# A change to a kernel

A Trainium2 kernel in raw Bass. Each change is traced through the code before it is run; then its result is given, and at the end why.

## The inputs

From the reference program:

~~~python
D_MODEL = 1024
BATCH = 1
SEQ = 256
DEPTH = 2
N_EVEN = (DEPTH + 1) // 2
N_ODD = DEPTH // 2
EPS = 1e-6
GRID_W = 64
MEM_LEN = 256
MEM_HEADS = 4
MEM_HEAD_DIM = 64
MEM_WIDTH = MEM_HEADS * MEM_HEAD_DIM
NA_HEADS = 12
NA_HEAD_DIM = 64
NA_WIDTH = NA_HEADS * NA_HEAD_DIM
NA_WIN_ROWS = 8
NA_WIN_COLS = 16
NA_QBLOCK = 16
NA_BAND = 32
GLA_HEADS = 4
GLA_DK = 96
GLA_DV = 192
GLA_KW = GLA_HEADS * GLA_DK
GLA_VW = GLA_HEADS * GLA_DV
GLA_GATE_RANK = 16
GLA_GATE_NORM = 16.0
GLA_CHUNK = 64
D_FF = 2816
N_EXPERTS = 8
TOP_K = 2
D_FF_EXPERT = 3584
MOE_BLOCK = 256
MIX_WIDTH = NA_WIDTH + MEM_WIDTH
EVEN_IN = 3 * NA_WIDTH + MEM_WIDTH
ODD_IN = 2 * GLA_KW + 2 * GLA_VW + 2 * GLA_GATE_RANK + MEM_WIDTH
kernel_name = "hybrid_natten_gla_moe_encoder"
_drawn_inputs = setup_inputs
def setup_inputs(seed: int = 0) -> dict:
    key = jax.random.key(seed)
    ks = iter(jax.random.split(key, 32))
    D = D_MODEL
    def nrm(shape, scale):
        return scale * jax.random.normal(next(ks), shape, jnp.float32)
    def gain(shape):
        return 1.0 + nrm(shape, 0.02)
    return {
        "x": nrm((BATCH, SEQ, D), 1.0),
        "mem": nrm((BATCH, MEM_LEN, D), 1.0),
        "even_norm1": gain((N_EVEN, D)),
        "even_w_in": nrm((N_EVEN, D, EVEN_IN), D ** -0.5),
        "even_rpb": nrm((N_EVEN, NA_HEADS, 2 * NA_WIN_ROWS - 1, 2 * NA_WIN_COLS - 1), 0.2),
        "even_w_out": nrm((N_EVEN, MIX_WIDTH, D), MIX_WIDTH ** -0.5),
        "even_norm2": gain((N_EVEN, D)),
        "even_w_gate": nrm((N_EVEN, D, D_FF), D ** -0.5),
        "even_w_up": nrm((N_EVEN, D, D_FF), D ** -0.5),
        "even_w_down": nrm((N_EVEN, D_FF, D), D_FF ** -0.5),
        "odd_norm1": gain((N_ODD, D)),
        "odd_w_in": nrm((N_ODD, D, ODD_IN), D ** -0.5),
        "odd_w_gk_fwd": nrm((N_ODD, GLA_GATE_RANK, GLA_KW), GLA_GATE_RANK ** -0.5),
        "odd_b_gk_fwd": nrm((N_ODD, GLA_KW), 0.1),
        "odd_w_gk_bwd": nrm((N_ODD, GLA_GATE_RANK, GLA_KW), GLA_GATE_RANK ** -0.5),
        "odd_b_gk_bwd": nrm((N_ODD, GLA_KW), 0.1),
        "odd_g_norm": gain((N_ODD, GLA_DV)),
        "odd_w_out": nrm((N_ODD, MIX_WIDTH, D), MIX_WIDTH ** -0.5),
        "odd_norm2": gain((N_ODD, D)),
        "odd_w_router": nrm((N_ODD, D, N_EXPERTS), D ** -0.5),
        "odd_w_gate": nrm((N_ODD, N_EXPERTS, D, D_FF_EXPERT), D ** -0.5),
        "odd_w_up": nrm((N_ODD, N_EXPERTS, D, D_FF_EXPERT), D ** -0.5),
        "odd_w_down": nrm((N_ODD, N_EXPERTS, D_FF_EXPERT, D), D_FF_EXPERT ** -0.5),
        "mem_norm": gain((D,)),
        "w_mem_kv": nrm((D, 2 * MEM_WIDTH), D ** -0.5),
        "final_norm": gain((D,)),
    }
def setup_inputs(seed=0):
    import zlib
    import numpy as np
    out = dict(_drawn_inputs(seed))
    spreads = {}
    factors = {'even_norm1': 2.964,
     'odd_b_gk_fwd': 17.678,
     'mem_norm': 8.0,
     'final_norm': 21.973,
     'even_norm2': 5.982,
     'odd_w_gk_fwd': 7.024,
     'odd_w_gk_bwd': 8.0,
     'odd_b_gk_bwd': 8.0,
     'odd_g_norm': 59.508,
     'odd_norm2': 8.0,
     'odd_norm1': 2.762}
    for name, (base, spread) in spreads.items():
        noise = np.random.default_rng([zlib.crc32(name.encode()), seed]).standard_normal(out[name].shape)
        drawn = base * np.exp(spread * noise) if base else spread * noise
        out[name] = __import__('jax').numpy.asarray(drawn.astype(out[name].dtype))
    for name, factor in factors.items():
        out[name] = (out[name] * factor).astype(out[name].dtype)
    return out
~~~

## The kernel

This version passes the check below. Parts that the changes do not touch are left out, as marked.

~~~python
from contextlib import ExitStack
import concourse.bass as bass
from concourse import mybir
ALU = mybir.AluOpType
ACT = mybir.ActivationFunctionType
F32 = mybir.dt.float32
F32R = mybir.dt.float32r
I32 = mybir.dt.int32
U32 = mybir.dt.uint32
AX_X = mybir.AxisListType.X
P = 128
D = 1024
T = 256
TT = T // P
KD = D // P
# ... lines 16 to 30 left out
E = 8
# ... lines 32 to 47 left out
MAX_UNITS = E + 3
UCOLS = MAX_UNITS + 1
# ... lines 50 to 86 left out
def shape_constants(np):
# ... lines 88 to 97 left out
    put("ident", (i == j) * 1.0)
# ... lines 99 to 121 left out
def build(nc, col, tables, shifts, x, mem, gains, rpb, gate_aug, g_norm, router, mem_kv, even_in, even_out,
          even_gate, even_up, even_down, odd_in, odd_out, exp_gate, exp_up, exp_down, out):
    with ExitStack() as ctx:
        def sb(name, shape, dt=F32):
            return ctx.enter_context(nc.sbuf_tensor(name, shape, dt))
        def sem(name):
            return ctx.enter_context(nc.semaphore(name))
        ps = ctx.enter_context(nc.psum_tensor("ps", [P, 8, 512], F32))
        raw = sb("raw", [P, RAW, SLOT])
        w_hi = sb("w_hi", [P, CUT, SLOT], F32R)
        w_lo = sb("w_lo", [P, CUT, SLOT], F32R)
        h = sb("h", [P, TT, D])
        xn = sb("xn", [P, TT, D])
        xt_hi = sb("xt_hi", [P, KD, T], F32R)
        xt_lo = sb("xt_lo", [P, KD, T], F32R)
        hT_hi = sb("hT_hi", [P, 2, 512], F32R)
        hT_lo = sb("hT_lo", [P, 2, 512], F32R)
        gain = sb("gain", [P, D])
        EARLY = P + GRID_W
        cst = sb("cst", [P, max(a + n for a, n in col.values())])
        mkT = sb("mkT", [P, 2, T])
        mv = sb("mv", [P, 2, 256])
        ss = sb("ss", [P, 6 * TT, 2])
        rstd = sb("rstd", [P, 6 * TT])
        gain_of = sb("gain_of", [P, 5 * KD])
        mhalf = sb("mhalf", [P, 8])
        stat = sb("stat", [P, 20, 2, 3])
        gnb = gain[:, 0:DV]
        pick_w = sb("pick_w", [P, TT, 2])
        spare_row = sb("spare_row", [P, 1])
# ... lines 152 to 159 stand in the diff
        states = sb("states", [P, 2, 3, DV])
        ARENA = 13464
        rt_sb = states[:].rearrange("p d k n -> p (d k n)")[:, 0:KD * E].rearrange("p (k e) -> p k e", k=KD)
        with nc.sbuf_tensor("memT", [P, 2, KD, T], F32R) as memT:
            memT_hi, memT_lo = memT[:, 0], memT[:, 1]
        arena = sb("arena", [P, ARENA])
        top = [0]
        def take(n):
            a = top[0]
            top[0] += n
            assert top[0] <= ARENA, top[0]
            return arena[:, a:a + n]
        def const(name, rows=P):
            a, n = col[name]
            return cst[0:rows, a:a + n]
        ident, iota = const("ident"), const("iota")
        v0 = take(TT * 768).rearrange("p (t n) -> p t n", t=TT)
        s_a = take(2 * 2 * T).rearrange("p (b t m) -> p b t m", b=2, t=2)
        pT_a = take(2 * 2 * T).rearrange("p (b j q) -> p b j q", b=2, j=2)
        take(2 * KD * T - top[0])
        mem_at = top[0]
        bias = take(NA_HEADS * NDR * GRID_W).rearrange("p (x c) -> p x c", c=GRID_W)
        gain_rows = arena[0:5 * KD, mem_at:mem_at + P]
        qkT = take(14 * T).rearrange("p (i t) -> p i t", t=T)
        rp_a = take(NA_HEADS * RPB_R).rearrange("p (h r) -> p h r", r=RPB_R)
        shift = take(SHIFT_W)
# ... lines 186 to 189 left out
        qg = take(GH * T).rearrange("p (h t) -> p h t", h=GH)
        kg = take(GH * T).rearrange("p (h t) -> p h t", h=GH)
        v1 = take(TT * VW).rearrange("p (t n) -> p t n", t=TT)
        sg = take(TT * VW).rearrange("p (t n) -> p t n", t=TT)
        qm1 = take(2 * T).rearrange("p (i t) -> p i t", i=2)
        glog = take(2 * TT * KW).rearrange("p (d t n) -> p d t n", d=2, t=TT)
        kdt = glog
        bt = take(2 * GH * T).rearrange("p (d x) -> p d x", d=2)
        qe_at = top[0]
        qe = take(2 * GH * T).rearrange("p (d x) -> p d x", d=2)
        ke_at = top[0]
        ke = take(2 * GH * T).rearrange("p (d x) -> p d x", d=2)
        blast = take(2 * GH * NCH).rearrange("p (d n) -> p d n", d=2)
        decay = take(2 * GH * NCH).rearrange("p (d n) -> p d n", d=2)
        gss = take(3 * 2 * GH).rearrange("p (x n) -> p x n", x=3)
# ... lines 205 to 210 left out
        gk_w = take(2 * KW)
        zT = take(T)
# ... lines 213 to 217 left out
        silu_sb = take(2 * 512).rearrange("p (b n) -> p b n", b=2)
        hid = take(2 * 512).rearrange("p (b n) -> p b n", b=2)
        pick = take(TT * P).rearrange("p (t s) -> p t s", t=TT)
        u_slot = take(TT * UCOLS).rearrange("p (t u) -> p t u", t=TT)
        u_wt = take(TT * UCOLS).rearrange("p (t u) -> p t u", t=TT)
        unit_f = take(4)
# ... lines 224 to 226 left out
        gx_hi, gx_lo = xt_hi[:, :, 0:P], xt_lo[:, :, 0:P]
# ... lines 228 to 238 left out
            return ps[0:DK, 6 - 2 * d:8 - 2 * d, :].rearrange("p b (n c) -> p (b n) c", c=CH)
        def mixed(pair, p):
            return pair[0][:, p, :] if p < 4 else pair[1][:, (p - 4) // 2, T * (p % 2):T * (p % 2 + 1)]
        def out0_ps(c, t):
            return ps[:, (0, 1, 6, 7)[2 * c + t], :]
        def o_ps(i, t):
            return ps[:, 6 + i % 2, DV * t:DV * (t + 1)]
        def out_ps(first_bank, c, t):
            return ps[:, 4 + (first_bank + 2 * c + t) % 4, :]
        top[0] = r_at
        def by_expert():
            return take(TT * E).rearrange("p (t e) -> p t e", t=TT)
        r_logit, r_cand, r_one1, r_one2, r_rest, r_mask = (by_expert() for _ in range(6))
        r_m1, r_m2, r_idx, r_gap, r_gap_exp, r_w1, r_w2 = (take(TT) for _ in range(7))
        r_over, r_number = take(E), take(E)
# ... lines 254 to 260 stand in the diff
            return ps[0:DK, bank, DV * place:DV * (place + 1)]
        landed = [sem(f"landed_{r}") for r in range(RAW)]
        moe_land = [sem(f"moe_land_{q}") for q in range(MOE_SEMS)]
        hi_ready, lo_ready, slot_done = sem("hi_ready"), sem("lo_ready"), sem("slot_done")
        tables_in, rpb_in, mem_in, x_in, gain_in, gains_in, early_in = (
            sem("tables_in"), sem("rpb_in"), sem("mem_in"), sem("x_in"), sem("gain_in"), sem("gains_in"), sem("early_in"))
        gnorm_in, router_in, gate_w_in, stored = (
            sem("gnorm_in"), sem("router_in"), sem("gate_w_in"), sem("stored"))
        half_ready, zT_ones, at_zeroed = sem("half_ready"), sem("zT_ones"), sem("at_zeroed")
        sumsq_ready, eps_added, rstd_ready, gains_turned, gains_ready, xn_gained = (
            sem("sumsq_ready"), sem("eps_added"), sem("rstd_ready"), sem("gains_turned"), sem("gains_ready"),
            sem("xn_gained"))
        xn_ready = [sem(f"xn_ready_{t}") for t in range(TT)]
        turned, xt_hi_ready, xt_lo_ready = sem("turned"), sem("xt_hi_ready"), sem("xt_lo_ready")
        kv_copied_a, kv_copied_v = sem("kv_copied_a"), sem("kv_copied_v")
        rp_zeroed, rp_parts, bias_mm, bias_ready = sem("rp_zeroed"), sem("rp_parts"), sem("bias_mm"), sem("bias_ready")
        in0_copied_a, in0_copied_v = sem("in0_copied_a"), sem("in0_copied_v")
        scores_done, scores_max, probs_exp, probs_ready, probs_turned, probsT_ready, heads_done = (
            sem("scores_done"), sem("scores_max"), sem("probs_exp"), sem("probs_ready"),
            sem("probs_turned"), sem("probsT_ready"), sem("heads_done"))
        mix_hi, mix_lo, out_bank, out_added = sem("mix_hi"), sem("mix_lo"), sem("out_bank"), sem("out_added")
        ff_silu, ff_hid, ff_hi, ff_lo, ff_bank, ff_added = (
            sem("ff_silu"), sem("ff_hid"), sem("ff_hi"), sem("ff_lo"), sem("ff_bank"), sem("ff_added"))
        in1_copied_a, in1_copied_v = sem("in1_copied_a"), sem("in1_copied_v")
        gk_zeroed, zT_ready, gate_done, gate_abs, gate_exp, gate_ln, gate_ready = (
            sem("gk_zeroed"), sem("zT_ready"), sem("gate_done"), sem("gate_abs"), sem("gate_exp"),
            sem("gate_ln"), sem("gate_ready"))
        cum_done, blast_ready, decay_ready, exps_done, diff_ready, qk_ready = (
            sem("cum_done"), sem("blast_ready"), sem("decay_ready"),
            sem("exps_done"), sem("diff_ready"), sem("qk_ready"))
        kd_exp, kd_ready, kd_turned, kdt_ready = (
            sem("kd_exp"), sem("kd_ready"), sem("kd_turned"), sem("kdt_ready"))
        state_done, states_ready, at_done, at_ready, o_done, o_squared, o_ms, o_rstd, o_ready = (
            sem("state_done"), sem("states_ready"), sem("at_done"), sem("at_ready"), sem("o_done"),
            sem("o_squared"), sem("o_ms"), sem("o_rstd"), sem("o_ready"))
# ... lines 296 to 303 stand in the diff
        pick_ready, slots_counted, slot_part, gathered, gx_hi_ready, gx_lo_ready = (
            sem("pick_ready"), sem("slots_counted"), sem("slot_part"), sem("gathered"),
            sem("gx_hi_ready"), sem("gx_lo_ready"))
        y_half, y_ready, slot_known, h_kept, pool_turn2 = (
            sem("y_half"), sem("y_ready"), sem("slot_known"), sem("h_kept"), sem("pool_turn2"))
        pool_turn, rows_kept, rows_counted, rows_known, rows_in = (
            sem("pool_turn"), sem("rows_kept"), sem("rows_counted"), sem("rows_known"), sem("rows_in"))
        h_back = [sem(f"h_back_{t}") for t in range(TT)]
        kp = "(k p) n -> p k n"
        block = ctx.enter_context(nc.Block())
        @block.sync
        def _(sp):
            def put(n, src):
                if n >= RAW:
                    sp.wait_ge(lo_ready, n - RAW + 1)
                k, width = src.shape[1], src.shape[2]
# ... lines 320 to 338 left out
            sp.dma_start(rt_sb[:], router.rearrange(kp, p=P)).then_inc(router_in, 16)
# ... lines 340 to 363 left out
            def expert_loads(base, e, count=UNIT_SLOTS, first_unit=False):
# ... lines 365 to 373 left out
                for j in range(count):
# ... lines 375 to 383 left out
                    for i, (_, dst) in enumerate(pieces):
                        sp.dma_start(dst.rearrange("p (k n) -> p k n", k=k),
                                     src[j][:, k * i:k * (i + 1), :]).then_inc(moe_land[j % MOE_SEMS], 16)
            expert_loads(0, 0, first_unit=True)
            with sp.Fori(1, E) as u:
                expert_loads(u * UNIT_SLOTS, u)
            sp.wait_ge(units_ready, 1)
            n_more = sp.value_load(unit_i[0:1, 0:1], min_val=0, max_val=3)
            for i in range(MAX_UNITS - E):
                with sp.If(n_more > i):
                    e = sp.value_load(unit_i[0:1, 1 + i:2 + i], min_val=0, max_val=E - 1)
                    expert_loads((E + i) * UNIT_SLOTS, e)
            expert_loads((n_more + E) * UNIT_SLOTS, 0, count=CUT - 1)
            sp.wait_ge(xn_gained, 2 * TT)
            next_gain(5)
            sp.wait_ge(h_kept, (n_more + E) * 16 + 16 * (TT + 1))
# ... lines 400 to 406 left out
        def _(act):
# ... lines 408 to 423 left out
            def mean_squares(i, src, pieces):
                for t, n in pieces:
                    cols = slice(512 * n, 512 * (n + 1))
                    act.activation(xn[:, t, cols], src[:, t, cols], ACT.Square, scale=float(D) ** -0.5,
                                   accum_out=ss[:, TT * i + t, n:n + 1]).then_inc(sumsq_ready, 1)
            def turned_high(i):
                for b in range(4):
                    act.wait_ge(turned, 4 * i + b + 1)
                    for k in (2 * b, 2 * b + 1):
                        ins = act.activation((memT_hi if i == 0 else xt_hi)[:, k, :],
                                             ps[:, b, T * (k % 2):T * (k % 2 + 1)], ACT.Copy,
                                             scale=gain_of[:, KD * i + k:KD * i + k + 1])
# ... lines 436 to 460 left out
            def mixed_high(m):
                act.wait_ge(heads_done, 2 * m + 2)
                act.activation(mixed((xt_hi, hT_hi), PAIRS0[m]), ps[:, 5, 0:T], ACT.Copy).then_inc(mix_hi, 1)
# ... lines 464 to 477 left out
            def in0_copy(b):
# ... lines 479 to 481 left out
                if c < 3:
                    dst, src = qkT[:, 4 * c:4 * c + 2, :], src.rearrange("p (i t) -> p i t", i=2)
                elif c == 3:
                    dst = v0[:, 0, 0:512]
                else:
                    dst, src = v0[:, :, 512:768], src.rearrange("p (t n) -> p t n", t=TT)
                act.activation(dst, src, ACT.Copy, scale=float(HEAD) ** -0.5 if c < 2 else 1.0).then_inc(in0_copied_a, 1)
# ... lines 489 to 547 left out
            act.activation(qm1.rearrange("p i t -> p (i t)"), ps[:, 5, :], ACT.Copy,
                           scale=float(HEAD) ** -0.5).then_inc(in1_copied_a, 1)
            products(I_Q + 1)
            act.activation(qg[0:DK, 0:2, :], pair_of(qg, 0), ACT.Copy, scale=float(DK) ** -0.5).then_inc(in1_copied_a, 1)
# ... lines 552 to 567 left out
            for d in range(2):
                for dst, sign in ((qe, 1.0), (ke, -1.0)):
                    act.activation(dst[0:DK, d].rearrange("p (n c) -> p n c", c=CH), cum_ps(d), ACT.Exp,
# ... lines 571 to 615 left out
            def heads_high(b):
                act.wait_ge(o_turned, b + 1)
                act.activation(xt_hi[:, 2 * b:2 * b + 2, :],
# ... lines 619 to 633 left out
            act.wait_ge(gap_ready, 1)
            act.activation(r_gap_exp, r_gap, ACT.Exp).then_inc(gap_exp, 1)
# ... lines 636 to 642 left out
            act.wait_ge(units_ready, 1)
            n_more = act.value_load(unit_i[0:1, 0:1], min_val=0, max_val=3)
            with act.Fori(0, n_more + E) as u:
# ... lines 646 to 691 left out
        def _(pool):
# ... lines 693 to 713 left out
            for i in range(GH):
                pool.wait_ge(o_squared, TT * (i + 1))
                k = slice(TT * i, TT * (i + 1))
                pool.tensor_scalar(gss[:, 1, k], gss[:, 0, k], 1.0 / DV, EPS, ALU.mult, ALU.add).then_inc(o_ms, 1)
# ... lines 718 to 735 left out
            pool.wait_ge(units_ready, 1)
            n_more = pool.value_load(unit_i[0:1, 0:1], min_val=0, max_val=3)
            with pool.Fori(0, n_more + E) as u:
                pool.wait_ge(rows_known, u + 1)
                pool.tensor_tensor(mhalf[:, 4:5], mhalf[:, 0:1], mhalf[:, 1:2], ALU.add).then_inc(pool_turn, 1)
# ... lines 741 to 745 left out
                pool.tensor_tensor(mhalf[:, 5:6], mhalf[:, 0:1], mhalf[:, 1:2], ALU.add).then_inc(pool_turn2, 1)
                pool.wait_ge(h_kept, 16 * (TT + 1))
                nc.gpsimd.indirect_dma_start(h_rows[:, :], bass.IndirectOffsetOnAxis(ap=row_to[:, 0:1], axis=0),
                                             y_rows, None, compute_op=ALU.add).then_inc(h_kept, 16)
            inverse_root(5)
        @block.vector
        def _(dve):
            cut = [0]
            own = [0]
            def mark(ins):
                ins.then_inc(dve_own, 1)
                own[0] += 1
            def settle():
                dve.wait_ge(dve_own, own[0])
            def low_to(last):
                while cut[0] <= last:
# ... lines 762 to 764 left out
                    dve.tensor_tensor(w_lo[:, n % CUT, 0:w], raw[:, n % RAW, 0:w],
                                      w_hi[:, n % CUT, 0:w].bitcast(F32), ALU.subtract).then_inc(lo_ready, 1)
# ... lines 767 to 770 left out
            def add_eps(i, pieces, tokens=range(TT)):
                for t in tokens:
                    k = TT * i + t
                    dve.wait_ge(sumsq_ready, 4 * i + pieces.index((t, 1)) + 1)
                    dve.tensor_scalar(ss[:, k, 0:1], ss[:, k, 0:1], ss[:, k, 1:2], EPS, ALU.add,
                                      ALU.add).then_inc(eps_added, 1)
# ... lines 777 to 792 left out
            def turned_low(i):
                for b in range(4):
                    dve.wait_ge(xt_hi_ready, 4 * i + b + 1)
                    hi, lo = (memT_hi, memT_lo) if i == 0 else (xt_hi, xt_lo)
                    for k in (2 * b, 2 * b + 1):
                        ins = dve.scalar_tensor_tensor(lo[:, k, :], ps[:, b, T * (k % 2):T * (k % 2 + 1)],
                                                       gain_of[:, KD * i + k:KD * i + k + 1], hi[:, k, :].bitcast(F32),
                                                       ALU.mult, ALU.subtract)
                    ins.then_inc(xt_lo_ready, 1)
            def scores_shifted(m):
                for a in range(2):
# ... lines 804 to 807 left out
                    else:
# ... lines 809 to 811 left out
                        for t in range(TT):
                            x0 = head * NDR + 2 - 2 * t
                            mark(dve.tensor_tensor(s_a[:, a, t, :], ps[:, 2 + a, T * t:T * (t + 1)],
                                                   bias[:, x0:x0 + ROWS, :].rearrange("p x c -> p (x c)"), ALU.add))
                        settle()
                    dve.tensor_reduce(stat[:, n, :, 0], scores, AX_X, ALU.max, negate=True).then_inc(scores_max, 1)
            def probs_scaled(m):
                for a in range(2):
                    n = 2 * m + a
                    dve.wait_ge(probs_exp, 2 * n + 2)
                    mark(dve.reciprocal(stat[:, n, :, 2], stat[:, n, :, 1]))
                    settle()
# ... lines 824 to 826 left out
            def mixed_low(m):
                dve.wait_ge(mix_hi, m + 1)
                p = PAIRS0[m]
                dve.tensor_tensor(mixed((xt_lo, hT_lo), p), ps[:, 5, 0:T], mixed((xt_hi, hT_hi), p).bitcast(F32),
                                  ALU.subtract).then_inc(mix_lo, 1)
            def add_out(slot0, banks, first_bank):
                for c in range(2):
                    low_to(slot0 + 2 * c + CUT)
                    for t in range(TT):
# ... lines 836 to 840 left out
                        dve.tensor_tensor(hs, hs, out_ps(first_bank, c, t), ALU.add).then_inc(out_added, 1)
            def bias_copy(g0, g1):
                for g in range(g0, g1):
                    n = min(7, GRID_W - 7 * g)
                    dve.wait_ge(bias_mm, g + 1)
                    dve.tensor_tensor(
# ... lines 847 to 849 left out
                        ALU.add).then_inc(bias_ready, 1)
            dve.wait_ge(gains_turned, 1)
            dve.tensor_copy(gain_of[:], ps[:, 7, 0:5 * KD]).then_inc(gains_ready, 1)
# ... lines 853 to 867 left out
            for q in (64, 96):
                r0 = DR0 - q // 32 % 2
                dve.wait_ge(rp_parts, q // 32 + 1)
                dve.tensor_tensor(rp_cut[q:q + 32], rp_a[q:q + 32, :, r0:r0 + NDR], rp_cut[q:q + 32].bitcast(F32),
                                  ALU.subtract).then_inc(rp_parts, 1)
# ... lines 873 to 875 left out
            def in0_copy(b):
# ... lines 877 to 879 left out
                if c in (0, 4):
                    i0 = 2 if c == 0 else 12
                    dve.tensor_scalar(qkT[:, i0:i0 + 2, :], src, float(HEAD) ** -0.5, None, ALU.mult
# ... lines 883 to 893 left out
                    scores_shifted(scored)
                    probs_scaled(scored)
                low_to(done + CUT - (1 if done < S_IN0 + 9 else 0))
            low_to(S_IN0 + 1)
            bias_copy(0, 2)
            step(S_IN0)
            step(S_IN0 + 1, copies=0)
            bias_copy(2, 4)
            bias_copy(4, 6)
            step(S_IN0 + 2, scored=0)
            in0_copy(1)
            bias_copy(6, 7)
            step(S_IN0 + 3, scored=1)
            bias_copy(7, 8)
            step(S_IN0 + 4, mixed=0)
# ... lines 909 to 917 stand in the diff
            step(S_IN0 + 9, copies=4, mixed=3, scored=5)
            step(S_OUT0, mixed=4, scored=6)
            step(S_OUT0 + 1, mixed=5, scored=7)
            mixed_low(6)
            low_to(S_FF)
            mixed_low(7)
            dve.wait_ge(tables_in, 16)
            for c in range(2):
                for t in range(TT):
                    if t == 0:
                        dve.wait_ge(out_bank, c + 1)
                    else:
                        dve.wait_ge(slot_done, S_OUT0 + 3 + c)
                    hs = h[:, t, 512 * c:512 * (c + 1)]
                    dve.tensor_tensor(hs, hs, out0_ps(c, t), ALU.add).then_inc(out_added, 1)
# ... lines 933 to 935 left out
            for c in range(FF_N):
# ... lines 937 to 943 left out
                dve.tensor_tensor(hT_lo[:, c % 2, :], hid[:, c % 2, :], hT_hi[:, c % 2, :].bitcast(F32),
                                  ALU.subtract).then_inc(ff_lo, 1)
            low_to(S_IN1 - 2 + CUT)
            for q, (t, n) in enumerate(BY_TOKEN):
# ... lines 948 to 952 left out
                dve.tensor_tensor(hs, hs, ps[:, 4 + 2 * t + n, :], ALU.add).then_inc(ff_added, 1)
# ... lines 954 to 959 left out
            dve.tensor_scalar(qg[0:DK, 2:4, :], ps[0:DK, 1, :].rearrange("p (h t) -> p h t", h=2), float(DK) ** -0.5,
                              None, ALU.mult).then_inc(in1_copied_v, 1)
            for i in range(4):
                g = glog[:, i // 2, i % 2, :]
                dve.wait_ge(gate_ln, i + 1)
                dve.scalar_tensor_tensor(g, ps[:, 4 + i, 0:KW], 0.0, g, ALU.min, ALU.subtract
# ... lines 966 to 968 left out
            for d in range(2):
# ... lines 970 to 972 left out
                dve.tensor_tensor(bt[0:DK, d].rearrange("p (n c) -> p n c", c=CH),
                                  blast[0:DK, d].unsqueeze(2).broadcast_to([DK, GH * NCH, CH]), cum_ps(d),
                                  ALU.subtract).then_inc(diff_ready, 1)
# ... lines 976 to 980 left out
            for d in range(2):
                for x, (dst, src) in enumerate(((qe, qg), (ke, kg))):
                    dve.wait_ge(exps_done, 2 * d + x + 1)
                    dve.tensor_tensor(dst[0:DK, d], dst[0:DK, d], src[0:DK].rearrange("p h t -> p (h t)"),
# ... lines 985 to 990 left out
            def mem1_norm(p):
                for i in (16 + 2 * p, 17 + 2 * p):
                    dve.wait_ge(probs_exp, 2 * i + 2)
                    mark(dve.reciprocal(stat[:, i, :, 2], stat[:, i, :, 1]))
                    settle()
# ... lines 996 to 998 left out
            def mem1_low(p):
                dve.wait_ge(mix_hi, 9 + p)
                dve.tensor_tensor(hT_lo[:, 0, T * p:T * (p + 1)], ps[:, 3, 0:T],
                                  hT_hi[:, 0, T * p:T * (p + 1)].bitcast(F32), ALU.subtract).then_inc(mix_lo, 1)
# ... lines 1003 to 1033 left out
            for i in range(GH):
# ... lines 1035 to 1038 left out
                for d in range(2):
                    mark(dve.tensor_copy(st[0:DK, d, 0, :], STATE_PS(d, 0)))
                for k in (1, 2):
                    settle()
                    for d in range(2):
                        n = k if d == 0 else 3 - k
                        f = decay[0:DK, d, NCH * i + n:NCH * i + n + 1]
                        ins = dve.scalar_tensor_tensor(st[0:DK, d, k, :], st[0:DK, d, k - 1, :], f,
                                                       STATE_PS(d, k), ALU.mult, ALU.add)
                        if k == 1:
                            mark(ins)
# ... lines 1050 to 1066 left out
            for b in range(3):
# ... lines 1068 to 1070 left out
                dve.tensor_tensor(xt_lo[:, 2 * b:2 * b + 2, :], ps[:, b, :].rearrange("p (k t) -> p k t", k=2),
                                  xt_hi[:, 2 * b:2 * b + 2, :].bitcast(F32), ALU.subtract).then_inc(mix_lo, 1)
            add_out(S_OUT1, 2, 0)
            add_eps(4, BY_HALF)
            norm(4, h, range(1, TT))
            turned_low(4)
            low_to(S_MOE - 2 + CUT)
            i8 = iota[:, 0:E]
            def over_t(a, n=E):
                return a.unsqueeze(1).broadcast_to([P, TT, n])
            def over_e(a):
                return a.unsqueeze(2).broadcast_to([P, TT, E])
            def first_of_largest(src, m, cand, idx, onehot):
                mark(dve.tensor_reduce(m, src, AX_X, ALU.max))
                settle()
                mark(dve.tensor_tensor(cand, src, over_e(m), ALU.is_equal))
                settle()
                mark(dve.scalar_tensor_tensor(cand, cand, -100.0, over_t(i8), ALU.mult, ALU.add))
                settle()
                mark(dve.tensor_reduce(idx, cand, AX_X, ALU.min))
# ... lines 1091 to 1100 stand in the diff
            settle()
            first_of_largest(r_rest, r_m2, r_cand, r_idx, r_one2)
            dve.tensor_tensor(r_gap, r_m2, r_m1, ALU.subtract).then_inc(gap_ready, 1)
            dve.tensor_tensor(r_mask, r_one1, r_one2, ALU.add).then_inc(masks_ready, 1)
            mark(dve.memset(u_slot, -1.0))
            mark(dve.memset(u_wt, 0.0))
            dve.wait_ge(gap_exp, 1)
            mark(dve.tensor_scalar(r_w1, r_gap_exp, 1.0, None, ALU.add))
            settle()
            mark(dve.reciprocal(r_w1, r_w1))
            settle()
            mark(dve.tensor_tensor(r_w2, r_gap_exp, r_w1, ALU.mult))
            settle()
            mark(dve.tensor_tensor(r_one1, r_one1, over_e(r_w1), ALU.mult))
            mark(dve.tensor_tensor(r_one2, r_one2, over_e(r_w2), ALU.mult))
            settle()
            mark(dve.tensor_tensor(u_wt[:, :, 0:E], r_one1, r_one2, ALU.add))
            dve.wait_ge(ranks_done, 1)
            dve.wait_ge(masks_ready, 1)
            mark(dve.scalar_tensor_tensor(r_cand, ps[:, 1, 0:TT * E].rearrange("p (t e) -> p t e", t=TT), 1.0,
                                          r_mask, ALU.add, ALU.mult))
            settle()
            mark(dve.tensor_scalar(u_slot[:, :, 0:E], r_cand, -1.0, None, ALU.add))
            def build_picks(v):
                for t in range(TT):
                    dve.tensor_scalar(pick[:, t, :], iota, u_slot[:, t, bass.ds(v, 1)], None,
                                      ALU.is_equal).then_inc(pick_ready, 1)
                dve.tensor_copy(pick_w[:, :, 1:2], u_wt[:, :, bass.ds(v, 1)]).then_inc(pick_ready, 1)
            def gather_low(v, b):
                dve.wait_ge(gx_hi_ready, v * 2 + (b + 1))
                dve.tensor_tensor(gx_lo[:, 4 * b:4 * b + 4, :],
                                  ps[:, 2 + b, :].rearrange("p (k t) -> p k t", k=4),
                                  gx_hi[:, 4 * b:4 * b + 4, :].bitcast(F32), ALU.subtract
                                  ).then_inc(gx_lo_ready, 1)
            mark(dve.tensor_copy(pick_w[:, :, 0:1], const("token").unsqueeze(2)))
            settle()
            build_picks(0)
            dve.wait_ge(ranks_done, 2)
            mark(dve.tensor_scalar(r_over, ps[:, 0, 0:E], float(P), None, ALU.is_gt))
            settle()
            mark(dve.tensor_tensor_scan(r_number, const("ones")[:, 0:E], r_over, 0.0, ALU.mult, ALU.add))
            settle()
            for j in range(3):
# ... lines 1144 to 1163 stand in the diff
            with dve.Fori(0, n_more + E) as u:
                done = [CUT - 1]
                def low_unit(last):
                    while done[0] <= last:
                        n = S_MOE + done[0]
                        dve.wait_ge(hi_ready, u * UNIT_SLOTS + (n + 1))
                        for at, src in moe_raw(done[0]):
                            cols = slice(at, at + src.shape[1])
                            ins = dve.tensor_tensor(w_lo[:, n % CUT, cols], src,
                                                    w_hi[:, n % CUT, cols].bitcast(F32), ALU.subtract)
                        ins.then_inc(lo_ready, 1)
                        done[0] += 1
                def hT_low(i):
                    dve.wait_ge(hT_hi_ready, u * NC + (i + 1))
                    dve.tensor_tensor(hT_lo[:, i % 2, :], ps[:, 4, :], hT_hi[:, i % 2, :].bitcast(F32),
                                      ALU.subtract).then_inc(hT_lo_ready, 1)
                low_unit(CUT - 1)
                for c in range(NC):
# ... lines 1182 to 1190 left out
                    if c == 4:
# ... lines 1192 to 1199 left out
                        dve.scalar_tensor_tensor(row_to[:], row, -1.0, spare_row[:], ALU.add, ALU.add
                                                 ).then_inc(slot_known, 1)
                        build_picks(u + 1)
                    if c == 5:
                        dve.wait_ge(rows_counted, u + 1)
                        dve.wait_ge(pool_turn, u + 1)
                        dve.tensor_scalar(row_of[:], ps[:, 7, 2:3], -1.0, 0.0, ALU.add, ALU.max).then_inc(rows_known, 1)
# ... lines 1207 to 1216 left out
        def _(pe):
            def mul3(dst, a, b, start, stop, shared=False):
                pe.matmul(dst, a[0], b[0], start=start, stop=False, skip_group_check=shared)
                pe.matmul(dst, a[0], b[1], start=False, stop=False, skip_group_check=shared)
                return pe.matmul(dst, a[1], b[0], start=False, stop=stop, skip_group_check=shared)
# ... lines 1222 to 1224 left out
            def part(pair, *idx):
                return [a[(slice(None),) + idx] for a in pair]
            xt = (xt_hi, xt_lo)
            hT = (hT_hi, hT_lo)
            def turn(i):
                for t in range(TT):
                    for k in range(KD):
# ... lines 1232 to 1234 left out
                        ins = pe.transpose(ps[:, k // 2, o:o + P], xn[:, t, P * k:P * (k + 1)], ident)
                        if t == 1 and k % 2 == 1:
                            ins.then_inc(turned, 1)
            def tokens_of(k, tok):
                return part(xt, k, tok)
            def mixed_of(k, tok):
                return part(xt, k, tok) if k < 6 else part(hT, 0, slice(T * (k - 6) + tok.start, T * (k - 6) + tok.stop))
            def project(n0, groups, fresh=None, bank_done=None, halves=range(2), before_last=None, second=(),
                        left=tokens_of):
                for half in halves:
# ... lines 1245 to 1249 left out
                    for g, (dst, form, tok, cols) in enumerate(groups):
                        if before_last is not None and half == 0 and g == len(groups) - 1:
                            before_last()
                        for k4 in range(4):
                            k = 4 * half + k4
                            a = part(w, k4, cols)
                            b = left(k, tok)
                            if form == "by token":
                                a, b = b, a
                            ins = mul3(dst, a, b, k == 0 and g not in second, k == KD - 1, shared=bool(second))
# ... lines 1260 to 1263 left out
            tok = [slice(P * t, P * (t + 1)) for t in range(TT)]
# ... lines 1265 to 1274 left out
            def scores(m):
# ... lines 1276 to 1279 left out
                for t in range(TT):
                    for a in range(2):
                        r, head = slice(HEAD * a, HEAD * (a + 1)), 2 * PAIRS0[m] + a
                        ins = pe.matmul(ps[:, 2 + a, T * t:T * (t + 1)], q_of(head)[r, tok[t]], k_of(head)[r, :],
# ... lines 1284 to 1286 left out
            def turn_probs(m, a):
# ... lines 1288 to 1291 left out
                for t in range(TT):
                    for j in range(2):
                        o = T * j + P * t
                        ins = pe.transpose(ps[:, 4, o:o + P], s_a[:, a, t, P * j:P * (j + 1)], ident)
                ins.then_inc(probs_turned, 1)
            def heads_out(m):
# ... lines 1298 to 1300 left out
                for j in range(2):
                    for a in range(2):
                        r, head = slice(HEAD * a, HEAD * (a + 1)), 2 * PAIRS0[m] + a
                        ins = pe.matmul(ps[r, 5, 0:T], v_of(head, j), pT_a[:, a, j, :],
                                        start=(j == 0), stop=(j == 1), skip_group_check=True)
# ... lines 1306 to 1316 left out
            def memory_of(k, tok):
                return part((memT_hi, memT_lo), k, tok)
            pe.wait_ge(early_in, 16)
            pe.wait_ge(gains_in, 16)
            pe.transpose(ps[:, 7, 0:5 * KD], gain_rows, ident[0:5 * KD, 0:5 * KD]).then_inc(gains_turned, 1)
            turn(0)
            kv = ([(ps[:, 4 + i, 0:T], "by feature", all_t, slice(P * i, P * (i + 1))) for i in range(2)]
                  + [(ps[:, 6 + t, 0:256], "by token", tok[t], slice(256, 512)) for t in range(TT)])
# ... lines 1325 to 1328 left out
            def in0_block(b, half):
# ... lines 1330 to 1336 left out
                elif c == 3:
                    gs = [(place[i], "by token", tok[i // 2], slice(256 * (i % 2), 256 * (i % 2) + 256))
                          for i in range(4)]
                else:
                    gs = [(place[t], "by token", tok[t], slice(0, 256)) for t in range(TT)]
# ... lines 1342 to 1384 left out
            def out0_products(j, ks):
# ... lines 1386 to 1388 left out
                for t in range(TT):
                    for k in ks:
                        a = part(xt, k, tok[t]) if k < 4 else part(hT, (k - 4) // 2, slice(T * (k % 2) + P * t, T * (k % 2) + P * (t + 1)))
                        ins = mul3(out0_ps(c, t), a, part(w, k % 4), j < 2 and k == ks[0], k == 3)
# ... lines 1393 to 1426 left out
            def project_out(slot0, first_bank, fresh, before_last=None, left=tokens_of):
                for c in range(2):
                    project(slot0 + 2 * c, [(out_ps(first_bank, c, t), "by token", tok[t], slice(0, 512))
# ... lines 1430 to 1432 left out
            for c in range(FF_N + 1):
                if c < FF_N:
                    for kind in ("gate", "up"):
                        n = ff_slot(kind, c)
                        w = slot(n, KD)
# ... lines 1438 to 1440 left out
                        for j in range(2):
                            for k in range(KD):
                                if n == S_FF and j == 0 and k % 2 == 0:
                                    pe.wait_ge(xt_lo_ready, 8 + k // 2 + 1)
                                ins = mul3(ps[:, 2 * (c % 2) + (kind == "up"), T * j:T * (j + 1)],
                                           part(w, k, slice(P * j, P * (j + 1))), part(xt, k, all_t),
                                           k == 0, k == KD - 1)
                        ins.then_inc(slot_done, 1)
                if c >= 1:
# ... lines 1450 to 1454 left out
                    for t in range(TT):
                        for half in range(2):
                            for j in range(2):
                                ins = mul3(ps[:, 4 + 2 * t + half, :],
                                           part(hT, i % 2, slice(T * j + P * t, T * j + P * (t + 1))),
                                           part(w, j, slice(512 * half, 512 * (half + 1))),
# ... lines 1461 to 1476 left out
            for i in range(4):
                d, t = i // 2, i % 2
                pe.matmul(ps[:, 4 + i, 0:KW], zT[0:2 * RANK + 1, tok[t]], gk_w[0:2 * RANK + 1, KW * d:KW * (d + 1)],
# ... lines 1480 to 1491 left out
            def by_token(n0, banks, halves=range(2)):
                project(n0, [(ps[:, banks[t], 0:384], "by token", tok[t], slice(0, 384)) for t in range(TT)],
# ... lines 1494 to 1498 left out
            for i in range(4):
                d, t = i // 2, i % 2
                pe.wait_ge(kd_ready, d + 1)
                for hd in range(GH):
                    o = T * hd + P * t
                    ins = pe.transpose(ps[:, 4 + i, DK * hd:DK * (hd + 1)], bt[0:DK, d, o:o + P], ident[0:DK, 0:DK])
# ... lines 1505 to 1507 left out
            def mem1_scores(p):
                if p == 1:
                    pe.wait_ge(probs_exp, 2 * 17 + 2)
                for t in range(TT):
                    for a in range(2):
                        r = slice(HEAD * a, HEAD * (a + 1))
                        ins = pe.matmul(ps[:, 4 + a, T * t:T * (t + 1)], qm1[r, p, tok[t]], mkT[r, p, :],
# ... lines 1515 to 1517 left out
            def mem1_turn(p):
                for i in (16 + 2 * p, 17 + 2 * p):
# ... lines 1520 to 1522 left out
                    for t in range(TT):
                        for j in range(2):
                            o = T * j + P * t
                            ins = pe.transpose(ps[:, 6 + i % 2, o:o + P], s_b[:, i % 3, t, P * j:P * (j + 1)], ident)
                    ins.then_inc(probs_turned, 1)
            def mem1_out(p):
# ... lines 1529 to 1531 left out
                for j in range(2):
                    for a in range(2):
                        r = slice(HEAD * a, HEAD * (a + 1))
                        hd = 2 * p + a
                        ins = pe.matmul(ps[r, 3, 0:T], mv[:, j, HEAD * hd:HEAD * (hd + 1)], pT_b[:, a, j, :],
                                        start=(j == 0), stop=(j == 1), skip_group_check=True)
# ... lines 1538 to 1573 left out
            def turn_heads(b):
                pe.wait_ge(o_ready, TT * (b + 2))
                for k in (2 * b, 2 * b + 1):
                    for t in range(TT):
                        o = T * (k % 2) + P * t
                        ins = pe.transpose(ps[:, b, o:o + P], o1[:, t, P * k:P * (k + 1)], ident)
# ... lines 1580 to 1585 left out
            for i in range(GH):
# ... lines 1587 to 1600 left out
                for t in range(TT):
                    c0 = DV * t
                    pe.matmul(ps[:, 6 + i % 2, c0:c0 + DV], at[:, i % 2, t, :], v1[:, t, DV * i:DV * (i + 1)],
                              start=True, stop=False, skip_group_check=True)
                    for d in range(2):
                        for half in range(2):
                            n = 2 * t + half
                            o = T * i + CH * n
                            k = n - 1 if d == 0 else 2 - n
                            if 0 <= k <= 2:
                                ins = pe.matmul(ps[CH * half:CH * half + CH, 6 + i % 2, c0:c0 + DV],
                                                qe[0:DK, d, o:o + CH], state_bufs[i % 2][0:DK, d, k, :],
                                                start=False, stop=True, skip_group_check=True)
                ins.then_inc(o_done, 1)
            turn_heads(1)
            project_out(S_OUT1, 0, [(mix_lo, 12), (mix_lo, 13)], before_last=lambda: turn_heads(2), left=mixed_of)
            turn(4)
            pe.wait_ge(rt_cut, 2)
            pe.wait_ge(xt_hi_ready, 20)
# ... lines 1620 to 1630 stand in the diff
            pe.matmul(ps[:, 1, 0:E], before, r_mask[:, 0, :], start=True, stop=True)
            for dst, second in ((ps[:, 1, E:2 * E], before), (ps[:, 0, 0:E], ones)):
                pe.matmul(dst, ones, r_mask[:, 0, :], start=True, stop=False)
                pe.matmul(dst, second, r_mask[:, 1, :], start=False, stop=True).then_inc(ranks_done, 1)
            def gather(v, b):
                pe.wait_ge(pick_ready, v * 3 + 2)
                for k in range(4 * b, 4 * b + 4):
                    for t in range(TT):
                        ins = pe.matmul(ps[:, 2 + b, P * (k % 4):P * (k % 4 + 1)], xn[:, t, P * k:P * (k + 1)],
                                        pick[:, t, :], start=(t == 0), stop=(t == 1))
                ins.then_inc(gathered, 1)
            pe.wait_ge(xn_gained, 2 * TT)
            for b in range(2):
                gather(0, b)
            pe.wait_ge(units_ready, 1)
            n_more = pe.value_load(unit_i[0:1, 0:1], min_val=0, max_val=3)
            gx = (gx_hi, gx_lo)
            with pe.Fori(0, n_more + E) as u:
# ... lines 1649 to 1651 left out
                def hidden(kind, c):
                    for half in range(2):
# ... lines 1654 to 1656 left out
                        for k4 in range(4):
                            k = 4 * half + k4
                            ins = mul3(ps[:, 2 * (c % 2) + (kind == "up"), :], part(gx, k), part(w, k4),
                                       k == 0, k == KD - 1)
                        ins.then_inc(slot_done, 1)
                def turn_hidden(i):
# ... lines 1663 to 1665 left out
                    for j in range(4):
                        ins = pe.transpose(ps[:, 4, P * j:P * (j + 1)], hid[:, i % 2, P * j:P * (j + 1)], ident)
                    ins.then_inc(hid_turned, 1)
                def down(i, between=None):
                    pe.wait_ge(hT_lo_ready, u * NC + (i + 1))
                    for half in range(2):
# ... lines 1672 to 1674 left out
                        for n in range(2):
                            for k2 in range(2):
                                j = 2 * half + k2
                                ins = mul3(ps[:, 5 + n, :], part(hT, i % 2, slice(P * j, P * (j + 1))),
                                           part(w, k2, slice(512 * n, 512 * (n + 1))),
# ... lines 1680 to 1689 left out
                def turn_rows(u, b):
                    pe.wait_ge(rows_in, u * 16 + 16)
                    for k in range(4 * b, 4 * b + 4):
                        ins = pe.transpose(ps[:, 2 + b, P * (k % 4):P * (k % 4 + 1)], gx_rows[:, P * k:P * (k + 1)],
                                           ident)
# ... lines 1695 to 1757 left out
~~~

## The check

Each version is built for the chip and then run in the instruction-level simulator with its race detector on. The run must end, and the outputs must be finite and agree with the reference within bounds. A version can fail by a data race, a semaphore race, a deadlock, NaN or inf, wrong values, a read of memory that it has not written, or a refusal by the build. The simulator fills memory that was never written with NaN and refuses most reads of bytes that still belong to an earlier tile. The race detector takes semaphore waits and drains, with what follows from them, as order. Queue order serves between TensorE's matmuls and transposes, except in the row-tile case below; on another engine it does not order a compute instruction's write after an earlier compute instruction's read, whatever the distance. It also counts as data races, when nothing orders them, two engines on one PSUM bank and 32-partition quadrant, reads included; two matmuls from different row tiles of one tiling mode into one bank and quadrant; and two Pool instructions in which different Q7 cores both read or both write the same 16 partitions, the cores being counted from each operand's start partition. A wait on an engine's compute instruction covers its earlier compute instructions. Most reads of SBUF or PSUM bytes last written under another tensor's name are refused, padding included.

## Change 1, to the kernel above

~~~diff
--- before.py
+++ after.py
@@ -152,8 +152,8 @@
         row_to = sb("row_to", [P, 1], U32)
         slot_wt = sb("slot_wt", [P, 1])
         h_rows = nc.dram_tensor("h_rows", (T + P, D), F32, kind="Internal").ap()
-        rt_hi = sb("rt_hi", [P, KD, E], F32R)
-        rt_lo = sb("rt_lo", [P, KD, E], F32R)
+        rt = sb("rt", [P, KD, 2 * E], F32R)
+        rt_hi, rt_lo = rt[:, :, 0:E], rt[:, :, E:2 * E]
         unit_i = sb("unit_i", [P, 4], I32)
         row_of = sb("row_of", [P, 1], U32)
         xn_rows = nc.dram_tensor("xn_rows", (T, D), F32, kind="Internal").ap()
@@ -254,7 +254,6 @@
         r_sel = take(3 * E).rearrange("p (j e) -> p j e", j=3)
         r_prod = take(3 * E).rearrange("p (j e) -> p j e", j=3)
         r_sum = take(3)
-        r_logitT = take(T)
         assert top[0] <= ARENA - ARENA_PLACES * HALF
         def STATE_PS(d, k):
             bank, place = ((0, 0), (1, 0), (0, 1))[k] if d == 0 else ((1, 1), (2, 0), (5, 0))[k]
@@ -296,8 +295,8 @@
         sgn_ready, o_turned = sem("sgn_ready"), sem("o_turned")
         rt_cut = sem("rt_cut")
         dve_own = sem("dve_own")
-        logitsT_done, logitsT_copied, logits_done, gap_ready, gap_exp, masks_ready, ranks_done, units_ready = (
-            sem("logitsT_done"), sem("logitsT_copied"), sem("logits_done"), sem("gap_ready"), sem("gap_exp"), sem("masks_ready"),
+        logits_done, gap_ready, gap_exp, masks_ready, ranks_done, units_ready = (
+            sem("logits_done"), sem("gap_ready"), sem("gap_exp"), sem("masks_ready"),
             sem("ranks_done"), sem("units_ready"))
         silu_ready, hid_ready, hid_turned, hT_hi_ready, hT_lo_ready = (
             sem("silu_ready"), sem("hid_ready"), sem("hid_turned"), sem("hT_hi_ready"), sem("hT_lo_ready"))
@@ -909,9 +908,9 @@
             step(S_IN0 + 5, copies=2, mixed=1)
             bias_copy(8, BIAS_GROUPS)
             dve.wait_ge(router_in, 16)
-            dve.tensor_copy(rt_hi[:], rt_sb[:]).then_inc(rt_cut, 1)
+            dve.tensor_copy(rt_hi, rt_sb[:]).then_inc(rt_cut, 1)
             dve.wait_ge(rt_cut, 1)
-            dve.tensor_tensor(rt_lo[:], rt_sb[:], rt_hi[:].bitcast(F32), ALU.subtract).then_inc(rt_cut, 1)
+            dve.tensor_tensor(rt_lo, rt_sb[:], rt_hi.bitcast(F32), ALU.subtract).then_inc(rt_cut, 1)
             step(S_IN0 + 6, scored=2)
             step(S_IN0 + 7, copies=3, scored=3)
             step(S_IN0 + 8, mixed=2, scored=4)
@@ -1091,10 +1090,10 @@
                 settle()
                 mark(dve.tensor_tensor(onehot, cand, over_e(idx), ALU.is_equal))
                 settle()
-            dve.wait_ge(logitsT_done, 1)
-            dve.tensor_copy(r_logitT[0:E], ps[0:E, 0, 0:T]).then_inc(logitsT_copied, 1)
             dve.wait_ge(logits_done, 1)
-            mark(dve.tensor_copy(r_logit, ps[:, 0, 0:TT * E].rearrange("p (t e) -> p t e", t=TT)))
+            mark(dve.tensor_copy(r_logit, ps[:, 4:4 + TT, 0:E]))
+            settle()
+            mark(dve.tensor_tensor(r_logit, ps[:, 4:4 + TT, E:2 * E], r_logit, ALU.add))
             settle()
             first_of_largest(r_logit, r_m1, r_cand, r_idx, r_one1)
             mark(dve.scalar_tensor_tensor(r_rest, r_one1, NEG, r_logit, ALU.mult, ALU.add))
@@ -1144,20 +1143,22 @@
                 mark(dve.scalar_tensor_tensor(r_sel[:, j, :], r_number, float(j + 1), r_over,
                                               ALU.is_equal, ALU.mult))
             settle()
-            for dst, vals, off in ([(unit_f[:, 1:4], i8, 0.0)]
-                                   + [(u_slot[:, t, E:E + 3], u_slot[:, t, 0:E], -float(P)) for t in range(TT)]
-                                   + [(u_wt[:, t, E:E + 3], u_wt[:, t, 0:E], 0.0) for t in range(TT)]):
+            def of_further_units(dst, vals, off):
                 mark(dve.tensor_tensor(r_prod, r_sel, vals.unsqueeze(1).broadcast_to([P, 3, E]), ALU.mult))
                 settle()
                 mark(dve.tensor_reduce(r_sum, r_prod, AX_X, ALU.add))
                 settle()
                 mark(dve.tensor_scalar(dst, r_sum, off, None, ALU.add))
                 settle()
+            of_further_units(unit_f[:, 1:4], i8, 0.0)
             mark(dve.tensor_copy(unit_f[:, 0:1], r_number[:, E - 1:E]))
             settle()
             dve.tensor_copy(unit_i[:], unit_f).then_inc(units_ready, 1)
             for b in range(2):
                 gather_low(0, b)
+            for t in range(TT):
+                of_further_units(u_slot[:, t, E:E + 3], u_slot[:, t, 0:E], -float(P))
+                of_further_units(u_wt[:, t, E:E + 3], u_wt[:, t, 0:E], 0.0)
             dve.memset(ss[:, TT * 5:TT * 6, :], 0.0).then_inc(y_ready, 1)
             dve.wait_ge(units_ready, 1)
             n_more = dve.value_load(unit_i[0:1, 0:1], min_val=0, max_val=3)
@@ -1620,11 +1621,11 @@
             for k in range(KD):
                 if k % 2 == 0:
                     pe.wait_ge(xt_lo_ready, 16 + k // 2 + 1)
-                ins = mul3(ps[0:E, 0, 0:T], part((rt_hi, rt_lo), k), part(xt, k), k == 0, k == KD - 1)
-            ins.then_inc(logitsT_done, 1)
-            pe.wait_ge(logitsT_copied, 1)
-            for t in range(TT):
-                ins = pe.transpose(ps[:, 0, E * t:E * (t + 1)], r_logitT[0:E, tok[t]], ident[0:E, 0:E])
+                for t in range(TT):
+                    pe.matmul(ps[:, 4 + t, 0:2 * E], xt_hi[:, k, tok[t]], rt[:, k, :], start=(k == 0), stop=False,
+                              skip_group_check=True)
+                    ins = pe.matmul(ps[:, 4 + t, 0:E], xt_lo[:, k, tok[t]], rt_hi[:, k, :], start=False,
+                                    stop=(k == KD - 1), skip_group_check=True)
             ins.then_inc(logits_done, 1)
             pe.wait_ge(masks_ready, 1)
             before, ones = const("before"), const("ones")
~~~

### Trace

1. The hunks in order.
- Hunk 1: `rt_hi` and `rt_lo` become the column halves of one F32R tensor `rt` of shape [128, 8, 16].
- Hunk 2: `r_logitT = take(T)` is removed.
- Hunk 3: semaphores `logitsT_done` and `logitsT_copied` are removed.
- Hunk 4: the VectorE cut of `rt_sb` writes the two views and still raises `rt_cut` twice.
- Hunk 5: VectorE forms `r_logit` from banks 4 and 5, columns 0:8 plus 8:16, and the `logitsT_done` wait and copy go.
- Hunk 6: the four passes that write `u_slot[:, t, 8:11]` and `u_wt[:, t, 8:11]` move behind `units_ready` and `gather_low(0, b)`.
- Hunk 7: TensorE writes token-major logits into `ps[:, 4 + t]`; the transposes and the `logitsT_copied` wait go.

2. Hunks 1 to 3. `rt` takes 8 × 16 × 4 = 512 bytes per partition, the sum of the two 256-byte tensors it replaces. The arena top falls by 256 elements. The diff removes both uses of each dropped semaphore and both uses of `r_logitT`. These hunks add no space and leave no printed dangling name.

3. Hunk 4. Is all of `rt` written under that name before it is read? The copy writes `rt[:, :, 0:8]`, `dve.wait_ge(rt_cut, 1)` orders the subtraction behind it, and the subtraction writes `rt[:, :, 8:16]`. All 16 columns of all 8 k are covered, without padding. TensorE passes `pe.wait_ge(rt_cut, 2)` before its first read. The strided views step 16 elements along the partition's own row, and both SBUF inputs start at partition 0.

4. Hunk 7, shapes. The stationary operand `xt_hi[:, k, tok[t]]` is [128, 128] F32R. The moving operand `rt[:, k, :]` is [128, 16], and `rt_hi[:, k, :]` is a contiguous [128, 8]. The outputs are [128, 16] and [128, 8] fp32 inside one bank. The Trainium skill does not say that a float32r matmul has a minimum moving width, so any such limit is a residual risk for the build. Both widths are even, and both operands carry the same dtype.

5. Hunk 7, accumulation. At k=0, t=0 the first matmul has `start=True` on bank 4. The Trainium skill's page "PSUM — Partial Sum Buffer" states that such a matmul clears the written-bits of its whole bank on the quadrants it writes, and that later matmuls add where the bit is set. It writes columns 0:16 and sets their bits, so the `xt_lo` matmul adds into 0:8. At k=0, t=1 the start falls on bank 5 and leaves bank 4 alone. At k=4 and k=7 all four matmuls add. Each bank therefore sees exactly one start, and it is the first write.

6. Values. Columns 0:8 hold x_hi·rt_hi + x_lo·rt_hi, and columns 8:16 hold x_hi·rt_lo. Their sum is the three terms of `mul3`. The `xt_lo_ready` waits are 17, 18, 19, 20 at k = 0, 2, 4, 6, matching `turned_low(4)`, which raises it once per pair of k after 16 earlier increments. The logits are the same terms summed in another order.

7. Are banks 4 and 5 free when TensorE starts them? `project_out(S_OUT1, 0, ...)` uses `out_ps(0, c, t)` = bank 4 + 2c + t, so banks 4, 5, 6, 7. VectorE reads them in `add_out(S_OUT1, 2, 0)`. Later on the same engine `turned_low(4)` raises `xt_lo_ready` to 17, and TensorE waits for 17 before the first router matmul. By the check's rule a wait on an engine's compute instruction covers its earlier compute instructions, so the reads in `add_out` are finished. Any ScalarE read of banks 4 and 5 from the layer's earlier phases preceded the projection's own writes there, and `pe.wait_ge(xt_hi_ready, 20)` covers ScalarE up to `turned_high(4)` as well.

8. Hunk 5. `logits_done` sits on the last matmul (k=7, t=1), and queue order serves between TensorE instructions of one row tile, so both banks are complete. `ps[:, 4:6, 0:8]` is [128, 2, 8], the shape of `r_logit`; a later dimension stepping one bank stays in the partition. The add has one PSUM input and one SBUF input, within the limit of one PSUM tensor input. The `settle()` between copy and add orders the read of `r_logit`, and the next `settle()` precedes `first_of_largest`. The `own` count rises by one, with increment and wait generated together.

9. Next writers of banks 4 and 5. `turn_hidden` writes bank 4 and `down` writes banks 5 and 6. Both follow `pe.wait_ge(masks_ready, 1)`, whose increment comes on VectorE after the two reads. That wait closes the write-after-read.

10. What went with the removed waits? The rank matmuls write banks 1 and 0 after `masks_ready`. Their earlier readers are `turned_low(4)`, covered by `xt_lo_ready` 20 and by `masks_ready`, and `turned_high(4)`, covered by `xt_hi_ready` 20. `gather` writes banks 2 and 3 behind the same waits. The old `logitsT_copied` wait guarded only bank 0 and `r_logitT`.

11. Hunk 6, scratch buffers. The first pass ends in `settle()`. In the moved passes each of `r_prod`, `r_sum` and `dst` is followed by `settle()`, so pass two's write of `r_prod` is ordered after pass one's reduce, and likewise through pass five. The inputs `r_sel` and columns 0:8 were settled earlier. The neighbours are the `unit_i` copy, which reads `unit_f`, and `gather_low`, which touches `gx_lo`, `gx_hi` and banks 2 and 3. None overlaps the moved writes.

12. Who reads columns 8:11? `build_picks(v)` reads `u_slot[:, t, bass.ds(v, 1)]` and `u_wt`. `build_picks(0)` precedes the passes, and its reads are covered by the following marked instruction and its `settle()`. `build_picks(u + 1)` runs with v = 1 at u=0, v = 8 at u=7, and at most v = 11 at u=10, inside UCOLS = 12 and written by the memset. All these follow the last `settle()`. No printed line on another engine reads `u_slot` or `u_wt`.

13. Could early `units_ready` release another engine onto the scratch? The r_ buffers are taken from `r_at`, and `assert top[0] <= ARENA - ARENA_PLACES * HALF` keeps them below the reserved top of the arena. The definition of `r_at` and the load targets of `moe_raw` are left out. SP starts `expert_loads` before `units_ready`, so those targets were already live beside the r_ buffers. `hid` is written only after products on `gx_lo`, by lines that are left out.

14. Deadlock. `gather_low(0, b)` waits on `gx_hi_ready`, which depends on `gather(0, b)` and `pick_ready` 2 from `build_picks(0)`. The moved passes wait only on `dve_own`. `low_unit(CUT - 1)` and the `y_ready` memset come later in time with unchanged counts, so no cycle forms.

15. Weighing. No printed line yields a fault. The riskiest new access is the start write into banks 4 and 5, closed by `pe.wait_ge(xt_lo_ready, 16 + k // 2 + 1)`, and their reuse is closed by `pe.wait_ge(masks_ready, 1)`. What remains is a possible refusal of the narrow float32r matmuls and an unseen overlap of the scratch. The version should pass.

Verdict before the run: it passes the check (chance of passing: 90 in 100).

### Result

The version passed the check. It also gave the right result on a Trainium2 chip.

## Why change 1 passed

A near version failed with a data race:

~~~text
PsumBankConflict: PSUM bank conflict (core 0): PE WRITE(ps) and the earlier DVE READ(ps) both use PSUM bank 1, partitions 0-31, and nothing orders them: the earlier instruction is DVE instruction #370 and engine PE is only synchronized with DVE instructions through #368.
[cut]
~~~

From that version to this one:

~~~diff
--- before.py
+++ after.py
@@ -1092,7 +1092,7 @@
                 settle()
             dve.wait_ge(logits_done, 1)
-            mark(dve.tensor_copy(r_logit, ps[:, 0:TT, 0:E]))
+            mark(dve.tensor_copy(r_logit, ps[:, 4:4 + TT, 0:E]))
             settle()
-            mark(dve.tensor_tensor(r_logit, ps[:, 0:TT, E:2 * E], r_logit, ALU.add))
+            mark(dve.tensor_tensor(r_logit, ps[:, 4:4 + TT, E:2 * E], r_logit, ALU.add))
             settle()
             first_of_largest(r_logit, r_m1, r_cand, r_idx, r_one1)
@@ -1623,7 +1623,7 @@
                     pe.wait_ge(xt_lo_ready, 16 + k // 2 + 1)
                 for t in range(TT):
-                    pe.matmul(ps[:, t, 0:2 * E], xt_hi[:, k, tok[t]], rt[:, k, :], start=(k == 0), stop=False,
+                    pe.matmul(ps[:, 4 + t, 0:2 * E], xt_hi[:, k, tok[t]], rt[:, k, :], start=(k == 0), stop=False,
                               skip_group_check=True)
-                    ins = pe.matmul(ps[:, t, 0:E], xt_lo[:, k, tok[t]], rt_hi[:, k, :], start=False,
+                    ins = pe.matmul(ps[:, 4 + t, 0:E], xt_lo[:, k, tok[t]], rt_hi[:, k, :], start=False,
                                     stop=(k == KD - 1), skip_group_check=True)
             ins.then_inc(logits_done, 1)
~~~

The fragile place is the choice of PSUM banks for the token-major logits. TensorE starts after `pe.wait_ge(xt_lo_ready, 16 + k // 2 + 1)`, which is 17 at k=0. `turned_low(4)` reads `ps[:, b, ...]` for b = 0 to 3 and increments once per bank, so 17 frees bank 0 only. The earlier passing kernel wrote its logits to bank 0 alone, which that wait protected.

The near version wrote `ps[:, t, 0:2 * E]`, so t=1 hit bank 1 at k=0. The message names a PE write and a DVE read on bank 1, with PE synchronized through #368 and the read at #370. With two instructions per bank, #368 is likely the end of b=0 and #370 the k=3 read, at columns 256:512, disjoint from 0:16.

The rule comes from the message and from the Trainium skill's page "PSUM — Partial Sum Buffer": two engines on one bank and quadrant need ordering, even at disjoint columns. The near version on a chip: not run.

This version writes `ps[:, 4 + t, ...]`. The last printed VectorE reads of banks 4 and 5 are in `add_out(S_OUT1, 2, 0)`, ahead of `turned_low(4)`, so the wait for 17 covers them. `pe.wait_ge(masks_ready, 1)` orders later TensorE writes after the logit reads.

The trace in hindsight. Step 7 decided it: banks 4 and 5 were last read in `add_out`, and the wait for `xt_lo_ready` 17 covers those reads. Step 13 rested on left-out lines (`r_at`, the targets of `moe_raw`, the writes of `hid`). Step 14 rested on the unprinted increments of `gx_hi_ready`, and step 7's remark on earlier ScalarE reads partly on unprinted code. The result settles both open doubts of step 15: the build accepted the float32r matmuls of width 16 and 8, which also gave the right result on a chip, and the race detector found no overlap of the scratch with work released by the earlier `units_ready`.

To carry over. When a matmul group is moved or spread to other PSUM banks, compare the semaphore value waited for at the first write into each bank with the increment that follows that bank's last reader; a wait staged per k frees only the banks read up to that count.
